# A change to a kernel

A Trainium2 kernel in Tile for eight cores. Each change is traced through the code before it is run; then its result is given, and at the end why.

## The inputs

From the reference program:

~~~python
D_MODEL = 1024
BATCH = 1
SEQ = 512
DEPTH = 2
CTX_LEN = 256
GRID_W = 64
HEAD_DIM = 64
N_HEADS_A = (D_MODEL // 2) // HEAD_DIM
N_KV_A = N_HEADS_A // 4
GQA_GROUP = N_HEADS_A // N_KV_A
WINDOW = 128
BLOCK = 128
BAND = BLOCK + 2 * WINDOW
CONV_CH = D_MODEL // 4
CONV_W = 3
DIFF_DIM = 32
N_HEADS_C = (D_MODEL // 4) // (2 * DIFF_DIM)
N_EXPERTS = 16
EXPERT_FF = D_MODEL
CAPACITY_FACTOR = 2
ROPE_THETA = 10000.0
EPS = 1e-6
NEG_INF = -1e30
A_Q = N_HEADS_A * HEAD_DIM
A_KV = N_KV_A * HEAD_DIM
C_QK = N_HEADS_C * 2 * DIFF_DIM
C_V = N_HEADS_C * 2 * DIFF_DIM
PROJ_SPLITS = (A_Q, A_KV, A_KV, CONV_CH, CONV_CH, CONV_CH, C_QK, C_QK, C_V)
PROJ_DIM = A_Q + 2 * A_KV + 3 * CONV_CH + 2 * C_QK + C_V
MIX_DIM = A_Q + CONV_CH + C_V
kernel_name = 'hybrid_parallel_heads_ec_moe_dit'
_drawn_inputs = setup_float32
def setup_float32(seed: int = 0) -> dict:
    key = jax.random.key(0)
    ks = jax.random.split(key, 20)
    D = D_MODEL
    f32 = jnp.float32
    def nrm(k, shape, s):
        return jax.random.normal(k, shape, f32) * s
    return {
        'x': nrm(ks[0], (BATCH, SEQ, D), 1.0),
        'c': nrm(ks[1], (BATCH, D), 1.0),
        'ctx': nrm(ks[2], (BATCH, CTX_LEN, D), 1.0),
        'c_ctx': nrm(ks[3], (D,), 1.0),
        'w_ada': nrm(ks[4], (DEPTH, D, 6 * D), 0.5 * D ** -0.5),
        'b_ada': nrm(ks[5], (DEPTH, 6 * D), 0.02),
        'norm1': 1.0 + nrm(ks[6], (DEPTH, D), 0.02),
        'norm2': 1.0 + nrm(ks[7], (DEPTH, D), 0.02),
        'w_in': nrm(ks[8], (DEPTH, D, PROJ_DIM), D ** -0.5),
        'w_out': nrm(ks[9], (DEPTH, MIX_DIM, D), MIX_DIM ** -0.5),
        'attn_sink': nrm(ks[10], (DEPTH, N_HEADS_A), 0.5),
        'conv_w': nrm(ks[11], (DEPTH, CONV_W, CONV_CH), CONV_W ** -0.5),
        'diff_lambda': nrm(ks[12], (DEPTH, 4, DIFF_DIM), 0.1),
        'diff_subln': 1.0 + nrm(ks[13], (DEPTH, 2 * DIFF_DIM), 0.02),
        'router': nrm(ks[14], (DEPTH, D, N_EXPERTS), D ** -0.5),
        'w_gate': nrm(ks[15], (DEPTH, N_EXPERTS, D, EXPERT_FF), D ** -0.5),
        'w_up': nrm(ks[16], (DEPTH, N_EXPERTS, D, EXPERT_FF), D ** -0.5),
        'w_down': nrm(ks[17], (DEPTH, N_EXPERTS, EXPERT_FF, D), EXPERT_FF ** -0.5),
        'norm_final': 1.0 + nrm(ks[18], (D,), 0.02),
    }
def setup_float32(seed=0):
    import zlib
    import numpy as np
    out = dict(_drawn_inputs(seed))
    spreads = {}
    factors = {'norm1': 5.367,
     'norm2': 6.235,
     'attn_sink': 8.0,
     'diff_subln': 190.915,
     'norm_final': 23.819,
     'diff_lambda': 2.739}
    for name, (base, spread) in spreads.items():
        noise = np.random.default_rng([zlib.crc32(name.encode()), seed]).standard_normal(out[name].shape)
        drawn = base * np.exp(spread * noise) if base else spread * noise
        out[name] = __import__('jax').numpy.asarray(drawn.astype(out[name].dtype))
    for name, factor in factors.items():
        out[name] = (out[name] * factor).astype(out[name].dtype)
    return out
def setup_inputs():
    return {k: jnp.asarray(v).astype(jnp.bfloat16) for k, v in setup_float32(0).items()}
~~~

## The kernel

This version passes the check below. Parts that the changes do not touch are left out, as marked.

~~~python
import math
from contextlib import ExitStack
import ml_dtypes
import numpy as np
import concourse.bass as bass
import concourse.tile as tile
from concourse import mybir
F32 = mybir.dt.float32
BF = mybir.dt.bfloat16
I32 = mybir.dt.int32
ALU = mybir.AluOpType
ACT = mybir.ActivationFunctionType
# ... lines 13 to 17 left out
NPBF = ml_dtypes.bfloat16
# ... lines 19 to 52 left out
def _constants():
# ... lines 54 to 81 left out
    selc = np.zeros((128, 14, 128), np.float32)
# ... lines 83 to 96 left out
    return dict(
# ... lines 98 to 102 left out
        selc=selc.reshape(128, 14 * 128).astype(NPBF),
        sel36=sel36.astype(NPBF),
    )
def kernel(tc, ins, outs):
# ... lines 107 to 111 left out
    V, A, PE, mm = nc.vector, nc.scalar, nc.tensor, nc.tensor.matmul
    def bc(ap, shape):
        return ap.to_broadcast(shape)
    with ExitStack() as es:
        es.enter_context(tc.manual_schedule(engines={mybir.EngineType.SP}))
        wp = es.enter_context(tc.sbuf_pool(name="wp", bufs=1))
        sp = es.enter_context(tc.sbuf_pool(name="sp", bufs=1))
        st = es.enter_context(tc.sbuf_pool(name="st", bufs=1))
        pp = es.enter_context(tc.psum_pool(name="pp", bufs=1))
        def ps(name, dt=F32):
            return pp.tile([128, 1024 if dt == F32 else 2048], dt, name=name, tag="ps", bufs=2)
        def pb(name, dt=F32):
            return pp.tile([128, 512 if dt == F32 else 1024], dt, name=name, tag="pb", bufs=4)
        def allgather(name, dst, src, pattern, kind="repeat", sizes=None):
            sizes = sizes or ({"a": 16} if "(b a)" in pattern else None)
            with tc.collective(replica_groups=G8, shared_outs=[dst], sems=1, stream=name) as cc:
                (s,) = cc.sems
                inc = cc.remote_dma_broadcast_einops(dst, src, remote_sem=s, **{kind: pattern}, sizes=sizes)
                return cc.wait_inc(s, inc, acquire=[dst])
        def pe_order():
            return tc.manual_schedule(engines={mybir.EngineType.PE})
        def warm(cnt, src=None):
# ... lines 134 to 139 stand in the diff
                mybir.DependencyInfo(mybir.DependencyClass.Sync, mybir.DependencyReason.DATA),
                reason=why,
            )
        chain, gates = [], {}
        def wload(o, i):
            d = nc.sync.dma_start(out=o, in_=i)
            if len(chain) >= DEPTH:
                after(d, chain[-DEPTH], "bounded weight stream")
            chain.append(d)
# ... lines 149 to 151 left out
        def load_ada(l):
            ts = []
            for h in range(2):
                t = wt(f"ada{l}{h}")[:, 0:3072].rearrange("p (k n) -> p k n", k=4)
# ... lines 156 to 164 left out
        def load_win(l, between=None):
# ... lines 166 to 207 left out
        def load_moe(l, ts, part):
            every = [
                (e, nm, h) for e in range(2)
                for nm, h in (("w_gate", 0), ("w_up", 0), ("w_gate", 1), ("w_up", 1), ("w_down", 0), ("w_down", 1))
            ]
            for e, nm, h in every[part]:
                t = wt(f"{nm}{l}{e}{h}")[:].rearrange("p (k n) -> p k n", k=4)
                for q in range(2):
                    wload(
                        t[:, 2 * q:2 * q + 2],
                        ins[nm][l, e, h * 512 + q * 256:h * 512 + q * 256 + 256, :].rearrange(
                            "(k p) n -> p k n", p=128
                        ),
                    )
                ts[nm, e, h] = t
        bfc = sp.tile([128, 396], BF, name="bfc")
# ... lines 224 to 234 stand in the diff
            (0, ins["b_ada"].rearrange("l (k p) -> (l k) p", p=128)),
            (12, ins["norm1"].rearrange("l (k p) -> (l k) p", p=128)),
            (28, ins["norm2"].rearrange("l (k p) -> (l k) p", p=128)),
            (44, ins["norm_final"].rearrange("(k p) -> k p", p=128)),
            (52, ins["conv_w"].rearrange("l j (k p) -> (l j k) p", p=128)),
        ):
            nc.gpsimd.dma_start(out=vrow[r0:r0 + src.shape[0], :], in_=src)
        nc.gpsimd.dma_start(out=vrow[64:66, 0:64], in_=ins["diff_subln"][:, :])
        nc.gpsimd.dma_start(out=vrow[64:66, 64:128], in_=ins["diff_subln"][:, :])
        sinkb = sp.tile([128, 16], BF, name="sinkb")
        lamb = sp.tile([128, 256], BF, name="lamb")
        nc.gpsimd.dma_start(out=sinkb[:], in_=ins["attn_sink"].rearrange("l h -> (l h)").partition_broadcast(128))
        nc.gpsimd.dma_start(out=lamb[:], in_=ins["diff_lambda"].rearrange("l a d -> (l a d)").partition_broadcast(128))
        epsb = sp.tile([128, 1], F32, name="epsb")
        V.memset(epsb[:], EPS)
        f32c = sp.tile([128, 384 + 64 + 96], F32, name="f32c")
        swA, swC, bd = (f32c[:, i * 128:(i + 1) * 128] for i in range(3))
        iota, ind = f32c[:, 384:448], f32c[0:2, 448:544]
        selc = sp.tile([128, 14, 128], BF, name="selc")
# ... lines 254 to 264 left out
        def load_selc():
            wload(selc[:].rearrange("p a b -> p (a b)"), cst["selc"][:, :])
        win = load_win(0, (load_consts, load_selc))
        wload(maskt[:], cst["mask"][bass.ds(pid, 1), :, :].rearrange("o p f -> (o p) f"))
        k0 = len(chain)
        for l in range(2):
            wload(rout[:, l], ins["router"][l].rearrange("(k p) e -> p k e", p=128))
        gates["wout0"] = chain[k0]
        wout = load_wout(0)
        wload(trib[:], cst["tri"][:, :])
# ... lines 275 to 288 stand in the diff
            return st.tile([128, 8, 96], BF, name="sq", tag="sq")
        def stat(sq, n):
            pss = pb("pss")
            for k in range(8):
                mm(pss[:, 0:n], ones, sq[:, k, 0:n], start=(k == 0), stop=(k == 7))
            return rsqrt(pss[:, 0:n], n, 1.0 / 1024)
        def stat_rows(sq, n):
            pss = pb("psr")
# ... lines 297 to 301 left out
        def scale_feat(dst, src, a_, n, k0, k1, op=ALU.mult):
# ... lines 303 to 311 left out
        def by_r(dst, src, r, a, b):
            V.tensor_tensor(dst[:, a:b], src[:, a:b], bc(r.unsqueeze(1), [128, b - a, 96]), ALU.mult)
        def norm_mod(md, first, sq):
# ... lines 315 to 317 left out
            else:
# ... lines 319 to 322 left out
                warm(10)
            for a, b in HALVES:
                if first:
                    scale_feat(h, h[:, a:b], md["A1"], 96, a, b)
                else:
                    by_r(h, h, r, a, b)
                scale_feat(h, h[:, a:b], md["B1"], 96, a, b, ALU.add)
                split(hh, hl, h, 96, a, b)
            return hh, hl
        def modulation_mm(l, ada):
            pm = pb(f"pm{l}")
            for k in range(8):
                for t in range(6):
                    mm(
                        pm[:, t * 4:t * 4 + 4], ada[k // 4][:, k % 4, t * 128:(t + 1) * 128],
# ... lines 338 to 344 stand in the diff
            V.tensor_tensor(mo[:], mo[:], pmv[:, :, 1], ALU.add)
            md = sp.tile([128, 8, 12], F32, name=f"md{l}")
# ... lines 347 to 354 stand in the diff
                a = sp.tile([128, 8, 2], F32, name=f"modA{l}{i}")
                V.tensor_scalar(a[:], mv[:, i * 8:i * 8 + 8, :], 1.0, None, ALU.add)
                V.tensor_tensor(a[:], a[:], bc(nt[:, l].unsqueeze(2), [128, 8, 2]), ALU.mult)
                Aa.append(a)
            return dict(
                A1=Aa[0], A2=Aa[1],
                B1=mv[:, 0:8, :], g1=mv[:, 16:24, :], B2=mv[:, 24:32, :], g2=mv[:, 40:48, :],
            )
        def router_bias(l, md):
            bh = sp.tile([128, 2, 8, 2], BF, name=f"bh{l}")
            V.tensor_copy(bh[:, 0], md["B2"])
            V.tensor_tensor(bh[:, 1], md["B2"], bh[:, 0], ALU.subtract)
            p1 = pb("pb1")
# ... lines 368 to 370 left out
            bw = sp.tile([2, 16], F32, name=f"bw{l}")
            V.tensor_copy(bw[:], p1[0:2, 0:16])
            p2 = pb("pb2")
            mm(p2[0:96, 0:16], ind, bw[:], start=True, stop=True)
            lb = sp.tile([96, 16], F32, name=f"lb{l}")
            V.tensor_copy(lb[:], p2[0:96, 0:16])
            md["lb"] = lb
# ... lines 378 to 383 stand in the diff
            V.tensor_copy(cT[:], pc0[:, 0:16])
            sg = sp.tile([128, 16], F32, name="sg")
            A.activation(sg[:], cT[:], ACT.Exp, scale=-1.0)
            V.tensor_scalar(sg[:], sg[:], 1.0, None, ALU.add)
            V.reciprocal(sg[:], sg[:])
            V.tensor_tensor(sg[:], sg[:], cT[:], ALU.mult)
            sT = sp.tile([128, 8, 2, 2], BF, name="sT")
# ... lines 391 to 401 stand in the diff
            V.tensor_copy(vT[:], pv_[:, 0:66])
            bT = vT[:, 0:12].rearrange("p (l t) -> p l t", l=2)
            n1T = vT[:, 12:28].rearrange("p (l k) -> p l k", l=2)
            n2T = vT[:, 28:44].rearrange("p (l k) -> p l k", l=2)
# ... lines 406 to 421 stand in the diff
        rowfc = sp.tile([128, 1], F32, name="rowfc")
        def small_rows():
            skv = sinkb[:].rearrange("p (l i h) -> p l i h", l=2, h=2)
            V.tensor_copy(sinkx[0:64], skv[0:64, :, :, 0])
            V.tensor_copy(sinkx[64:128], skv[64:128, :, :, 1])
            skc = sinkb[:, 0:8].rearrange("p (g h) -> p g h", g=2)
            for i in range(4):
                V.tensor_copy(sinkc[32 * i:32 * i + 32], skc[32 * i:32 * i + 32, :, i])
            lm = sp.tile([128, 2, 2, 32], F32, name="lm")
            lbv = lamb[:].rearrange("p (l a b d) -> p l a b d", l=2, a=2, b=2)
            lams = sp.tile([128, 2, 2], F32, name="lams")
            for l in range(2):
                V.tensor_tensor(lm[:, l], lbv[:, l, :, 0, :], lbv[:, l, :, 1, :], ALU.mult)
            V.tensor_reduce(lams[:], lm[:], AX.X, ALU.add)
            A.activation(lams[:], lams[:], ACT.Exp)
            for l in range(2):
                li = 0.8 - 0.6 * math.exp(-0.3 * l)
                V.memset(rowf[0:64, l:l + 1], 1.0)
                V.tensor_tensor(rowf[64:128, l:l + 1], lams[64:128, l, 1:2], lams[64:128, l, 0:1], ALU.subtract)
                V.tensor_scalar(rowf[64:128, l:l + 1], rowf[64:128, l:l + 1], -li, None, ALU.add)
                if l == 0:
                    for i in range(4):
                        s = slice(32 * i, 32 * i + 32)
                        if i % 2 == 0:
                            V.memset(rowfc[s], 1.0)
                        else:
                            V.tensor_tensor(rowfc[s], lams[s, 0, 1:2], lams[s, 0, 0:1], ALU.subtract)
                            V.tensor_scalar(rowfc[s], rowfc[s], -li, None, ALU.add)
        hal = sp.tile([128, 10, 8], F32, name="hal")
        V.memset(hal[:], 0.0)
        SA, SC = 64 ** -0.5, 32 ** -0.5
        def layer(l, md, win, wout, moe, gate_on_v, gate_on_h, mid, sq1):
            last = l == 1
# ... lines 455 to 460 left out
            def proj(o, w, nt=96):
                for k in range(8):
                    mm(o[:, 0:nt], w[:, k], hh[:, k, 0:nt], start=(k == 0), stop=False)
                    mm(o[:, 0:nt], w[:, k], hl[:, k, 0:nt], start=False, stop=(k == 7))
# ... lines 465 to 484 left out
            qf = st.tile([128, 6, 96], F32, name="qf", tag="ht")
            for i in range(2):
                proj(pq[:, 512 + i * 96:608 + i * 96], win[f"qC{i}"], n)
            A.activation(
                qf[:, 4:6, 0:n], pq[:, 512:704].rearrange("p (a b) -> p a b", a=2)[:, :, 0:n], ACT.Copy, scale=SC
            )
            kg = ((0, 1, 0), (1, 3, 2))
            prk = pb("prk")
            swap(prk, kf, kg)
            pvv = pb("pvv")
            for o, m, w in ((0, 128, win["vA"]), (128, 256, win["vC"])):
                for k in range(8):
                    mm(pvv[0:96, o:o + m], hh[:, k, :], w[:, k], start=(k == 0), stop=False)
                    mm(pvv[0:96, o:o + m], hl[:, k, :], w[:, k], start=False, stop=(k == 7))
            rotate(kf, prk, kg)
# ... lines 500 to 509 stand in the diff
                for z in range(2):
                    if i < 2:
                        mm(o, selc[:, 10 + i * 2 + z], k2[:, z, 0], start=(z == 0), stop=(z == 1))
                    else:
                        hd = i - 2
                        mm(o, selc[:, 4 + (hd % 2) * 2 + z], k2[:, z, 1 + hd // 2], start=(z == 0), stop=(z == 1))
            ks = st.tile([128, 6, 96], BF, name="ks", tag="ks")
            A.activation(ks[:, 0:3].rearrange("p a b -> p (a b)"), pks[0][:, 0:288], ACT.Copy)
            ks_done = V.tensor_copy(ks[:, 3:6].rearrange("p a b -> p (a b)"), pks[1][:, 0:288])
            kall = sp.tile([128, 8, 6, 96], BF, name=f"kall{l}", tag="big1")
            allgather(
                "k", kall[:].rearrange("p r t q -> p r (t q)"), ks[:].rearrange("p t q -> p (t q)"),
                "R p f -> S p R f",
            )
            vs = st.tile([96, 2, 384], BF, name="vs", tag="vs")
            after(A.activation(vs[:, 0], pvv[0:96, 0:384], ACT.Copy), ks_done, "keys first")
            V.tensor_tensor(vs[:, 1], pvv[0:96, 0:384], vs[:, 0], ALU.subtract)
            vall = sp.tile([128, 6, 2, 384], BF, name=f"vall{l}", tag="big2")
            vwait = allgather(
                "v", vall[:].rearrange("p b z f -> p b (z f)"), vs[:].rearrange("p z f -> p (z f)"),
                "R (b a) f -> S (R a) b f",
            )
            after(gate_on_v, vwait, "exchange first")
            qx = st.tile([128, 2, 6, 64], BF, name="qx", tag="qx")
            qc = st.tile([128, 2, 6, 32], BF, name="qc", tag="qc")
            def split_q(a, b):
                A.activation(qx[:, 0, a:b], qf[:, a:b, 0:64], ACT.Copy)
                V.tensor_tensor(qx[:, 1, a:b], qf[:, a:b, 0:64], qx[:, 0, a:b], ALU.subtract)
# ... lines 538 to 543 stand in the diff
                qf[:, 0:4, 0:n], pq[:, 0:384].rearrange("p (a b) -> p a b", a=4)[:, :, 0:n], ACT.Copy, scale=SA
            )
            prq = pb("prqC")
# ... lines 547 to 558 stand in the diff
                    for j in range(2):
                        o = (hd % 2) * 256 + z * 128 + j * 64
                        mm(psq[hd // 2][:, o:o + 64], selc[:, (hd % 2) * 2 + j], qx[:, z, 4 + hd // 2, :], start=True, stop=True)
# ... lines 562 to 567 stand in the diff
                    for hl_ in range(2):
                        o = (i % 2) * 256 + z * 128 + hl_ * 64
                        mm(psq[i // 2][:, o:o + 64], selc[:, 8 + hl_], qx[:, z, i, :], start=True, stop=True)
# ... lines 571 to 614 stand in the diff
                nm = st.tile([128, 1], F32, name="nm", tag="nm", bufs=4)
                V.tensor_reduce(nm[:], S[:, 0:ww], AX.X, ALU.max, negate=True)
                P = st.tile([128, 776], BF, name="P", tag="P", bufs=3)
                sm = st.tile([128, 1], F32, name="sm", tag="sm", bufs=4)
                A.activation(P[:, 0:ww], S[:, 0:ww], ACT.Exp, bias=nm[:], accum_out=sm[:])
                V.reciprocal(sm[:], sm[:])
                if rf is None:
                    V.tensor_scalar(P[:, 0:w], P[:, 0:w], sm[:], None, ALU.mult)
                else:
                    V.tensor_scalar(P[:, 0:w], P[:, 0:w], sm[:], rf, ALU.mult, ALU.mult)
                return P
            def flip(P, w):
                pt = pb("pt", BF)
                for b in range(w // 128):
                    PE.transpose(pt[:, b * 128:(b + 1) * 128], P[:, b * 128:(b + 1) * 128], ident)
# ... lines 630 to 632 left out
            def flip_sum(P, w, i2_):
                pt = pb("pt")
# ... lines 635 to 637 left out
                A.activation(PT[:, 0:w // 2], pt[:, 0:w // 2], ACT.Copy)
# ... lines 639 to 645 left out
                            dst, lhs(b0 + i, z), PT[:, i * pitch + c0:i * pitch + c1],
                            start=(i == 0 and z == 0), stop=(i == nbk - 1 and z == 1),
                        )
# ... lines 649 to 654 stand in the diff
                def score():
                    S = ps("S")
                    for z in range(2):
                        mm(S[:, 0:512], qsC[:, h, z, :], kv_[:, 2 + h, 0:4], start=(z == 0), stop=(z == 1))
                    for z in range(2):
                        mm(S[:, 512:768], qsC[:, h, z, :], kv_[:, 2 + h, 4:6], start=(z == 0), stop=(z == 1))
                    return S
                def values(PT):
                    if hp == 0:
                        poC[u] = pb("poC")
# ... lines 665 to 667 left out
                return (
                    score, lambda S: softmax_rows(S, 768, False, rowf[:, l:l + 1]),
                    lambda P: flip_sum(P, 768, i2), values,
                )
            def tile_Cc(u):
                def score():
                    S = pb("Sc")
# ... lines 675 to 693 left out
            def tile_A(i):
                g = i // 2
                def score():
                    S = ps("S")
# ... lines 698 to 714 left out
            def tile_Ac(g):
                def score():
                    S = pb("Sc")
# ... lines 718 to 732 left out
            def diff_norm():
# ... lines 734 to 745 left out
            def conv_out():
                hv = hal[:].rearrange("p r (c j) -> p r c j", c=2)
                for d0, j, off in ((0, 1, 0), (65, 0, 2), (66, 3, 0), (99, 2, 2)):
                    V.tensor_copy(
                        up[:, :, d0:d0 + 1],
# ... lines 751 to 754 left out
                for c in range(2):
                    nc.gpsimd.tensor_scalar(yc[:, c], up[:, c, 0:98], cvT[:, l, 0, c:c + 1], None, ALU.mult)
                    for j in (1, 2):
                        nc.gpsimd.tensor_scalar(yt[:, c], up[:, c, j:j + 98], cvT[:, l, j, c:c + 1], None, ALU.mult)
                        nc.gpsimd.tensor_tensor(yc[:, c], yc[:, c], yt[:, c], ALU.add)
                nc.gpsimd.tensor_tensor(gb[:, :, 0:64], yc[:, :, 0:64], gb[:, :, 0:64], ALU.mult)
                if not last:
                    nc.gpsimd.tensor_tensor(gb[:, :, 64:96], yc[:, :, 66:98], gb[:, :, 64:96], ALU.mult)
# ... lines 763 to 797 stand in the diff
                        out_mm(d, k, False, k == 3 and d == b - 1)
            gt = st.tile([128, 8, 96], F32, name="gt", tag="h")
            xa = st.tile([128, 8, 96], F32, name="xa", tag="xa")
            sq = new_sq()
            hh, hl = new_split()
            plg, pss = pb("plg"), pb("psr")
            for a, b in HALVES:
                pv = pox[:, a * 128:b * 128].rearrange("p (k t) -> p k t", k=4)
                scale_feat(gt, pv, md["g1"], n, a, b)
                V.tensor_tensor(xT[:, a:b, 0:n], xT[:, a:b, 0:n], gt[:, a:b, 0:n], ALU.add)
                square(sq, n, a, b)
                scale_feat(xa, xT[:, a:b], md["A2"], n, a, b)
# ... lines 810 to 816 left out
            r2 = rms_rows(pss, n)
            aff = st.tile([96, 16], F32, name="aff", tag="aff")
            V.scalar_tensor_tensor(aff[0:n], plg[0:n, 0:16], r2, md["lb"][0:n], ALU.mult, ALU.add)
# ... lines 820 to 822 left out
            A.activation(aff[0:n], aff[0:n], ACT.Exp, bias=lgm[0:n], accum_out=lgs[0:n])
            V.reciprocal(lgs[0:n], lgs[0:n])
            aff_done = V.tensor_scalar(aff[0:n], aff[0:n], lgs[0:n], None, ALU.mult)
            affc = sp.tile([128, nb, 2], F32, name=f"affc{l}")
            allgather("affc", affc[:], aff[0:n], "R (b a) (S e) -> S (R a) b e", "rearrange", {"a": 16, "e": 2})
            pht = pb("pht", BF)
# ... lines 829 to 835 stand in the diff
            if gate_on_h is not None:
                after(gate_on_h, hwait, "exchange first")
            apc = st.tile([128, 6, 2, 3], BF, name="apc", tag="apc")
            are = st.tile([128, 6, 2], F32, name="are", tag="are")
# ... lines 840 to 844 left out
            warm(6)
            pat = pb("pat", BF)
            PE.transpose(pat[0:6 * nb, 0:128], apc[:, 0:nb].rearrange("p b e k -> p (b e k)"), ident)
# ... lines 848 to 850 left out
            for e in range(2):
                ar = ps("ar")
                ars.append(ar)
                for b in range(nb):
                    mm(
                        ar[:, b * 128:(b + 1) * 128], bc(sel36[0:6 * nb, b * 2 + e:b * 2 + e + 1], [6 * nb, 128]),
# ... lines 857 to 863 stand in the diff
            def rank_of(e):
                rk = st.tile([128, 6], F32, name="rk", tag="rk", bufs=2)
                pcs = pb("pcs")
                mm(pcs[:, 0:nb], ident, nkb[:, 0:nb], start=True, stop=False)
# ... lines 868 to 895 left out
            ns = 64 if last else 96
            def gather(e):
# ... lines 898 to 917 left out
                if not last:
# ... lines 919 to 921 left out
                    V.tensor_tensor(
                        xs[:, 4:8, 64:96], pcx[:, 4:8], bc(md["B2"][:, 4:8, 1:2], [128, 4, 32]), ALU.add
                    )
                return xs
            acts = [st.tile([128, 8, 96], BF, name="act", tag="P", bufs=3) for _ in range(2)]
            def gate_up(e, xs, fh):
                pg, pu = pb("pg"), pb("pu")
                for f in range(4):
                    fc = (fh * 4 + f) * 128
                    for nm, pt_ in (("w_gate", pg), ("w_up", pu)):
                        for k in range(8):
                            mm(
                                pt_[:, f * 128:f * 128 + ns], moe[nm, e, k // 4][:, k % 4, fc:fc + 128],
                                xs[:, k, 0:ns], start=(k == 0), stop=(k == 7),
                            )
# ... lines 937 to 949 stand in the diff
                    for f in range(8):
                        mm(
                            py[0:ns, 0:512], acts[e][:, f, 0:ns],
                            moe["w_down", e, f // 4][:, f % 4, dh * 512:(dh + 1) * 512],
                            start=(f == 0), stop=(f == 7),
                        )
                    o = slice(dh * 512, dh * 512 + 512)
                    A.activation(YX[64 * e:64 * e + 64, o], py[0:64, 0:512], ACT.Copy)
                    if not last:
# ... lines 959 to 965 stand in the diff
            gate_up(0, xs0, 1)
            gate_up(1, xs1, 0)
            gate_up(1, xs1, 1)
            ox2 = ohx[:].rearrange("p b e s -> p b (e s)")
            oc2 = ohc[:].rearrange("p b e s -> p b (e s)")
            pgt = pb("pgt")
            for b in range(4):
                mm(pgt[:, 0:6], ox2[:, b, :], apv[:, b, :], start=(b == 0), stop=(b == 3))
            if not last:
# ... lines 975 to 977 left out
            for e in range(2):
                V.tensor_reduce(
                    gx[64 * e:64 * e + 64, 0:1], pgt[64 * e:64 * e + 64, 3 * e:3 * e + 3], AX.X, ALU.add
                )
                if not last:
                    V.tensor_reduce(
                        gx[32 * e:32 * e + 32, 1:2], pgt[32 * e:32 * e + 32, 8 + 3 * e:11 + 3 * e], AX.X, ALU.add
                    )
            pw = pb("pw", BF)
            for b in range(4):
                PE.transpose(pw[:, b * 128:(b + 1) * 128], ox2[:, b, :], ident)
            WX = st.tile([128, 512], BF, name="WX", tag="WX")
            V.tensor_scalar(WX[:], pw[:, 0:512], gx[:, 0:1], None, ALU.mult)
            if not last:
                pwc = pb("pwc", BF)
                for b in range(2):
# ... lines 994 to 1004 stand in the diff
                    mm(pc_[:, 0:512], YX[:, k * 128:(k + 1) * 128], WX[:], start=True, stop=True)
                    src = pc_[:, 0:512].rearrange("p (b r a) -> p b r a", b=4, r=8)
                    if k % 2 == 0:
                        A.activation(pdv[:, k - a, 0:4], src, ACT.Identity, scale=md["g2"][:, k, 0:1])
                    else:
                        V.tensor_scalar(pdv[:, k - a, 0:4], src, md["g2"][:, k, 0:1], None, ALU.mult)
                    if not last:
                        pd_ = pb("pd")
                        mm(pd_[:, 0:256], YC[:, k * 128:(k + 1) * 128], WC[:], start=True, stop=True)
                        src = pd_[:, 0:256].rearrange("p (b r a) -> p b r a", b=2, r=8)
                        if k % 2 == 1:
# ... lines 1016 to 1022 stand in the diff
                prcs.append(prc)
# ... lines 1024 to 1035 stand in the diff
            return sqn
        ada1 = load_ada(1)
        k0 = len(chain)
        load_moe(0, moe, slice(11, 12))
# ... lines 1040 to 1047 left out
        def prefetch():
            nxt["md"] = modulation(1, modulation_mm(1, ada1))
        sq1 = layer(0, md0, win, wout, moe, gates["wout0"], gates["late0"], prefetch, None)
        sqf = layer(1, nxt["md"], win1, wout1, moe1, moe1_first, None, lambda: None, sq1)
        t = st.tile([128, 8, 96], F32, name="ft", tag="h")
        fh, fl = new_split()
# ... lines 1054 to 1069 left out
~~~

## The check

Each version is built for the chip and then run in the instruction-level simulator with its race detector on. The run must end, and the outputs must be finite and agree with the reference within bounds. A version can fail by a data race, a semaphore race, a deadlock, NaN or inf, wrong values, a read of memory that it has not written, or a refusal by the build. The simulator fills memory that was never written with NaN and refuses most reads of bytes that still belong to an earlier tile. Tile gives a tile its slot at its first write; tiles of one tag take their slots in the order in which the code first writes them, while other ready work may be reordered; a deadlock over slots is found when the kernel is built.

## Change 1, to the kernel above

~~~diff
--- before.py
+++ after.py
@@ -134,6 +134,12 @@
             w = pb("warm")
             for _ in range(cnt):
                 mm(w[:, 0:512], ident, trib[:] if src is None else src, start=True, stop=True)
+        def nosync(later, earlier, why):
+            tc.add_manual_dep(
+                later.ins, earlier.ins.name,
+                mybir.DependencyInfo(mybir.DependencyClass.NoSync, mybir.DependencyReason.DATA),
+                reason=why,
+            )
         def after(later, earlier, why):
             tc.add_manual_dep(
                 later.ins, earlier.ins.name,
@@ -224,11 +230,13 @@
         nc.sync.dma_start(out=bfc[:], in_=cst["bfc"][:, :])
         ident, ones, i2, i2c, nkb = bfc[:, 0:128], bfc[:, 128:256], bfc[:, 256:320], bfc[:, 320:384], bfc[:, 384:396]
         crow = sp.tile([16, 128], BF, name="crow")
-        nc.scalar.dma_start(out=crow[0:8, :], in_=ins["c"][0].rearrange("(k p) -> k p", p=128))
-        nc.scalar.dma_start(out=crow[8:16, :], in_=ins["c_ctx"].rearrange("(k p) -> k p", p=128))
+        nc.gpsimd.dma_start(out=crow[0:8, :], in_=ins["c"][0].rearrange("(k p) -> k p", p=128))
+        nc.gpsimd.dma_start(out=crow[8:16, :], in_=ins["c_ctx"].rearrange("(k p) -> k p", p=128))
         xin = st.tile([96, 1024], BF, name="xin", tag="ht")
         nc.scalar.dma_start(out=xin[0:64, :], in_=ins["x"][0, :, :])
         nc.scalar.dma_start(out=xin[64:96, :], in_=ins["ctx"][0, :, :])
+        LN, EXP = "natural_log_exp_and_others", "exp_and_others"
+        A.preload_act_table_set(LN)
         ada = load_ada(0)
         vrow = sp.tile([66, 128], BF, name="vrow")
         for r0, src in (
@@ -275,14 +283,17 @@
         wload(sel36[:], cst["sel36"][:, :])
         moe = {}
         load_moe(0, moe, slice(0, 11))
+        table = []
         segs_all = ((0, 64, 0), (64, 96, 1))
         def rsqrt(v, n, scale, np_=128):
             y = st.tile([128, n], F32, name="rsy", tag="rsy", bufs=2)
             t = st.tile([128, n], F32, name="rst", tag="rst", bufs=2)
-            A.activation(t[0:np_], v, ACT.Ln, bias=epsb[0:np_], scale=scale)
+            ln = A.activation(t[0:np_], v, ACT.Ln, bias=epsb[0:np_], scale=scale)
+            if table:
+                nosync(ln, table[-1], "table")
             A.activation(y[0:np_], t[0:np_], ACT.Exp, scale=-0.5)
             return y[0:np_]
-        HALVES = ((0, 4), (4, 8))
+        HALVES, PARTS = ((0, 4), (4, 8)), ((0, 5), (5, 8))
         def square(sq, n, a, b):
             A.activation(sq[:, a:b, 0:n], xT[:, a:b, 0:n], ACT.Square)
         def new_sq():
@@ -338,7 +349,7 @@
                         sT[:, k].rearrange("p z s -> p (z s)"), start=(k == 0 and t == 0), stop=(k == 7 and t == 5),
                     )
             return pm
-        def modulation(l, pm, between=None):
+        def modulation(l, pm):
             pmv = pm[:, 0:24].rearrange("p (t z s) -> p t z s", z=2, s=2)
             mo = sp.tile([128, 6, 2], F32, name=f"mo{l}")
             V.tensor_tensor(mo[:], pmv[:, :, 0], bc(bT[:, l].unsqueeze(2), [128, 6, 2]), ALU.add)
@@ -347,8 +358,6 @@
             w = allgather("mod", md[:], mo[:].rearrange("p t s -> p (t s)"), "R p f -> S p R f")
             if l == 0:
                 after(gates["kk0"], w, "exchange first")
-            if between is not None:
-                between()
             mv = md[:].rearrange("p r (t s) -> p (r t) s", s=2)
             Aa = []
             for i, nt in ((1, n1T), (4, n2T)):
@@ -378,6 +387,14 @@
         with tc.manual_schedule(
             engines={mybir.EngineType.PE, mybir.EngineType.DVE, mybir.EngineType.Activation}
         ):
+            xT = sp.tile([128, 8, 96], F32, name="xT")
+            pxt = pb("pxt", BF)
+            for k in range(8):
+                PE.transpose(pxt[:, k * 96:(k + 1) * 96], xin[:, k * 128:(k + 1) * 128], ident[0:96, 0:96])
+            V.tensor_copy(xT[:].rearrange("p k t -> p (k t)"), pxt[:, 0:768])
+            sq0 = new_sq()
+            for a, b in HALVES:
+                square(sq0, 96, a, b)
             pc0 = pb("pc0", BF)
             PE.transpose(pc0[:, 0:16], crow[:, :], ident[0:16, 0:16])
             cT = sp.tile([128, 16], F32, name="cT")
@@ -391,11 +408,9 @@
             sgv = sg[:].rearrange("p (s k) -> p k s", s=2)
             V.tensor_copy(sT[:, :, 0], sgv)
             V.tensor_tensor(sT[:, :, 1], sgv, sT[:, :, 0], ALU.subtract)
-            xT = sp.tile([128, 8, 96], F32, name="xT")
-            pxt = pb("pxt", BF)
-            for k in range(8):
-                PE.transpose(pxt[:, k * 96:(k + 1) * 96], xin[:, k * 128:(k + 1) * 128], ident[0:96, 0:96])
-            V.tensor_copy(xT[:].rearrange("p k t -> p (k t)"), pxt[:, 0:768])
+            h0 = st.tile([128, 8, 96], F32, name="h", tag="h")
+            r0 = stat(sq0, 96)
+            by_r(h0, xT, r0, 0, 8)
             pv_ = pb("pvec", BF)
             PE.transpose(pv_[:, 0:66], vrow[:, :], ident[0:66, 0:66])
             vT = sp.tile([128, 66], F32, name="vT")
@@ -406,16 +421,9 @@
             nfT = vT[:, 44:52]
             cvT = vT[:, 52:64].rearrange("p (l j k) -> p l j k", l=2, j=3)
             slT = vT[:, 64:66]
-            sq0 = new_sq()
-            for a, b in HALVES:
-                square(sq0, 96, a, b)
-            h0 = st.tile([128, 8, 96], F32, name="h", tag="h")
             pm0 = modulation_mm(0, ada)
-            def first_scale():
-                r0 = stat(sq0, 96)
-                warm(14, ada[0][:, 0, 0:512])
-                by_r(h0, xT, r0, 0, 8)
-            md0 = modulation(0, pm0, first_scale)
+            warm(10, ada[0][:, 0, 0:512])
+            md0 = modulation(0, pm0)
         sinkx = sp.tile([128, 2, 4], BF, name="sinkx")
         sinkc = sp.tile([128, 2], BF, name="sinkc")
         rowf = sp.tile([128, 2], F32, name="rowf")
@@ -500,10 +508,7 @@
             k2 = st.tile([128, 2, 3, 96], BF, name="k2", tag="k2")
             A.activation(k2[:, 0], kf[:], ACT.Copy)
             V.tensor_tensor(k2[:, 1], kf[:], k2[:, 0], ALU.subtract)
-            pcv = ps("pcv")
-            def slot(p, i):
-                o = (i // 5) * 512 + (i % 5) * 96
-                return p[:, o:o + 96]
+            pcv = pb("pcv0"), pb("pcv1")
             pks = pb("pks0"), pb("pks1")
             for i in range(6):
                 o = pks[i // 3][:, (i % 3) * 96:(i % 3) * 96 + 96]
@@ -538,6 +543,9 @@
                 if not last:
                     A.activation(qc[:, 0, a:b], qf[:, a:b, 64:96], ACT.Copy)
                     V.tensor_tensor(qc[:, 1, a:b], qf[:, a:b, 64:96], qc[:, 0, a:b], ALU.subtract)
+            def cproj(i):
+                o = i * 96 if i < 5 else 0
+                proj(pcv[i // 5][:, o:o + 96], win[f"c{i}"], n)
             for h in range(4):
                 proj(pq[:, h * 96:h * 96 + 96], win[f"qA{h}"], n)
             A.activation(
@@ -547,12 +555,12 @@
             swap(prq, qf, ((4, 6, 2),))
             rotate(qf, prq, ((4, 6, 2),))
             split_q(4, 6)
+            cproj(0)
             prq = pb("prqA")
             swap(prq, qf, ((0, 4, 0),))
             rotate(qf, prq, ((0, 4, 0),))
             split_q(0, 4)
-            for i in range(2):
-                proj(slot(pcv, i), win[f"c{i}"], n)
+            cproj(1)
             psq = pb("psqC0"), pb("psqC1")
             for hd in range(4):
                 for z in range(2):
@@ -562,6 +570,7 @@
             qsC = st.tile([128, 4, 2, 128], BF, name="qsC", tag="scr0")
             A.activation(qsC[:, 0:2].rearrange("p a b c -> p (a b c)"), psq[0][:, 0:512], ACT.Copy)
             V.tensor_copy(qsC[:, 2:4].rearrange("p a b c -> p (a b c)"), psq[1][:, 0:512])
+            cproj(2)
             psq = pb("psqA0"), pb("psqA1")
             for i in range(4):
                 for z in range(2):
@@ -571,44 +580,9 @@
             qsA = st.tile([128, 4, 2, 128], BF, name="qsA", tag="scr1")
             A.activation(qsA[:, 0:2].rearrange("p a b c -> p (a b c)"), psq[0][:, 0:512], ACT.Copy)
             V.tensor_copy(qsA[:, 2:4].rearrange("p a b c -> p (a b c)"), psq[1][:, 0:512])
-            for i in range(2, 6):
-                proj(slot(pcv, i), win[f"c{i}"], n)
-            if not last:
-                psq = pb("psqx0"), pb("psqx1")
-                for hd in range(4):
-                    for z in range(2):
-                        for j in range(2):
-                            o = hd * 128 + z * 64 + j * 32
-                            mm(psq[0][:, o:o + 32], selc[:, (hd % 2) * 2 + j], qc[:, z, 4 + hd // 2, :], start=True, stop=True)
-                for g in range(2):
-                    for z in range(2):
-                        for q in range(4):
-                            o = g * 256 + z * 128 + q * 32
-                            mm(psq[1][:, o:o + 32], selc[:, 8 + q % 2], qc[:, z, 2 * g + q // 2, :], start=True, stop=True)
-                qsx = st.tile([128, 1024], BF, name="qsx", tag="vs")
-                A.activation(qsx[:, 0:512], psq[0][:, 0:512], ACT.Copy)
-                V.tensor_copy(qsx[:, 512:1024], psq[1][:, 0:512])
-                qsCc = qsx[:, 0:512].rearrange("p (h z m) -> p h z m", h=4, z=2)
-                qsAc = qsx[:, 512:1024].rearrange("p (g z m) -> p g z m", g=2, z=2)
-            cin = st.tile([128, 2, 96], F32, name="cin", tag="cin")
-            gb = st.tile([128, 2, 96], F32, name="gb", tag="gb")
-            up = st.tile([128, 2, 100], F32, name="up", tag="up")
-            hs = st.tile([128, 2, 4], F32, name="hs", tag="hs")
-            if last:
-                V.memset(up[:], 0.0)
-                V.memset(hs[:], 0.0)
-            A.activation(cin[:, :, 0:n], pcv[:, 0:192].rearrange("p (a b) -> p a b", a=2)[:, :, 0:n], ACT.Copy)
-            A.activation(gb[:, :, 0:n], pcv[:, 192:384].rearrange("p (a b) -> p a b", a=2)[:, :, 0:n], ACT.Copy)
-            for c, o in ((0, 384), (1, 512)):
-                for a, b, d in ((0, 64, 1), (64, 96, 67)):
-                    if a < n:
-                        V.tensor_tensor(up[:, c, d:d + b - a], pcv[:, o + a:o + b], cin[:, c, a:b], ALU.mult)
-            for i, j in ((0, 1), (1, 64), (2, 67), (3, 98)):
-                if not last or i < 2:
-                    V.tensor_copy(hs[:, :, i:i + 1], up[:, :, j:j + 1])
-            allgather("hal", hal[:, 1:9, :], hs[:].rearrange("p c j -> p (c j)"), "R p f -> S p R f")
             if l == 0:
-                small_rows()
+                with tc.issue_after(ks_done.ins):
+                    small_rows()
             kv_ = kall[:].rearrange("p r t (b a) -> p t b r a", a=16)
             def softmax_rows(S, w, sink, rf):
                 ww = w + 1 if sink else w
@@ -649,6 +623,44 @@
             yh = st.tile([128, 8, 96], BF, name="yh", tag="yh")
             yl = st.tile([128, 8, 96], BF, name="yl", tag="yl")
             yT = st.tile([128, 2, 96], F32, name="yT", tag="yT")
+            gb = st.tile([128, 2, 96], F32, name="gb", tag="gb")
+            up = st.tile([128, 2, 100], F32, name="up", tag="up")
+            if not last:
+                qsx = st.tile([128, 1024], BF, name="qsx", tag="vs")
+                qsCc = qsx[:, 0:512].rearrange("p (h z m) -> p h z m", h=4, z=2)
+                qsAc = qsx[:, 512:1024].rearrange("p (g z m) -> p g z m", g=2, z=2)
+            def conv_in():
+                for i in range(3, 6):
+                    cproj(i)
+                if not last:
+                    psq = pb("psqx0"), pb("psqx1")
+                    for hd in range(4):
+                        for z in range(2):
+                            for j in range(2):
+                                o = hd * 128 + z * 64 + j * 32
+                                mm(psq[0][:, o:o + 32], selc[:, (hd % 2) * 2 + j], qc[:, z, 4 + hd // 2, :], start=True, stop=True)
+                    for g in range(2):
+                        for z in range(2):
+                            for q in range(4):
+                                o = g * 256 + z * 128 + q * 32
+                                mm(psq[1][:, o:o + 32], selc[:, 8 + q % 2], qc[:, z, 2 * g + q // 2, :], start=True, stop=True)
+                    A.activation(qsx[:, 0:512], psq[0][:, 0:512], ACT.Copy)
+                    V.tensor_copy(qsx[:, 512:1024], psq[1][:, 0:512])
+                cin = st.tile([128, 2, 96], F32, name="cin", tag="cin")
+                hs = st.tile([128, 2, 4], F32, name="hs", tag="hs")
+                if last:
+                    V.memset(up[:], 0.0)
+                    V.memset(hs[:], 0.0)
+                A.activation(cin[:, :, 0:n], pcv[0][:, 0:192].rearrange("p (a b) -> p a b", a=2)[:, :, 0:n], ACT.Copy)
+                A.activation(gb[:, :, 0:n], pcv[0][:, 192:384].rearrange("p (a b) -> p a b", a=2)[:, :, 0:n], ACT.Copy)
+                for c, o in ((0, 384), (1, 0)):
+                    for a, b, d in ((0, 64, 1), (64, 96, 67)):
+                        if a < n:
+                            V.tensor_tensor(up[:, c, d:d + b - a], pcv[c][:, o + a:o + b], cin[:, c, a:b], ALU.mult)
+                for i, j in ((0, 1), (1, 64), (2, 67), (3, 98)):
+                    if not last or i < 2:
+                        V.tensor_copy(hs[:, :, i:i + 1], up[:, :, j:j + 1])
+                allgather("hal", hal[:, 1:9, :], hs[:].rearrange("p c j -> p (c j)"), "R p f -> S p R f")
             poC = {}
             def tile_C(h):
                 u, hp = h // 2, (h % 2) * 64
@@ -763,35 +775,46 @@
                 A.activation(yh[:, 4:6, 0:n], gb[:, :, 0:n], ACT.Copy)
                 V.tensor_tensor(yl[:, 4:6, 0:n], gb[:, :, 0:n], yh[:, 4:6, 0:n], ALU.subtract)
             C, CC, AA, AC = tile_C, tile_Cc, tile_A, tile_Ac
+            pox_ = []
+            def out_mm(d, k, start, stop):
+                if not pox_:
+                    pox_.append(ps("pox"))
+                w = wout[k][:, d * 128:(d + 1) * 128]
+                o = pox_[0][:, d * 128:d * 128 + n]
+                mm(o, w, yh[:, k, 0:n], start=start, stop=False)
+                mm(o, w, yl[:, k, 0:n], start=False, stop=stop)
+            def out_part(ks):
+                for k in ks:
+                    for d in range(8):
+                        out_mm(d, k, k == 4 and d % 4 == 0, False)
             if last:
                 order = [C(0), AA(0), C(1), AA(1), C(2), C(3), AA(2), AA(3)]
-                hooks = {2: conv_out, 7: diff_norm}
+                hooks = {3: conv_out, 6: diff_norm}
             else:
-                order = [C(0), AA(0), C(1), AA(1), C(2), CC(0), C(3), CC(1), AA(2), AC(0), AA(3), AC(1)]
-                hooks = {3: conv_out, 9: diff_norm}
+                order = [C(0), AA(0), C(1), AC(0), C(2), AA(1), CC(0), C(3), CC(1), AC(1), AA(2), AA(3)]
+                hooks = {5: conv_out, 10: diff_norm}
             T = len(order)
             Ss = {t: order[t][0]() for t in range(2)}
             PTs = {}
             for t in range(T):
                 P = order[t][1](Ss.pop(t))
+                if t == 0:
+                    conv_in()
                 if t + 2 < T:
                     Ss[t + 2] = order[t + 2][0]()
+                if t == T - 2:
+                    out_part((4, 5))
+                if t == T - 1:
+                    out_part((0, 1))
                 PTs[t] = order[t][2](P)
                 if t:
                     order[t - 1][3](PTs.pop(t - 1))
                 if t in hooks:
                     hooks[t]()
+            out_part((6, 7))
             order[T - 1][3](PTs.pop(T - 1))
             router_bias(l, md)
-            pox = ps("pox")
-            def out_mm(d, k, start, stop):
-                w = wout[k][:, d * 128:(d + 1) * 128]
-                o = pox[:, d * 128:d * 128 + n]
-                mm(o, w, yh[:, k, 0:n], start=start, stop=False)
-                mm(o, w, yl[:, k, 0:n], start=False, stop=stop)
-            for ki, k in enumerate((4, 5, 6, 7, 0, 1)):
-                for d in range(8):
-                    out_mm(d, k, ki == 0 and d % 4 == 0, False)
+            pox = pox_[0]
             for a, b in HALVES:
                 for k in (2, 3):
                     for d in range(a, b):
@@ -829,7 +852,11 @@
             for k in range(8):
                 PE.transpose(pht[0:n, k * 128:(k + 1) * 128], hh[:, k, 0:n], ident)
             ht = st.tile([96, 1024], BF, name="ht", tag="ht")
-            after(A.activation(ht[0:n, 0:512], pht[0:n, 0:512], ACT.Identity, scale=r2), aff_done, "router first")
+            hta = A.activation(ht[0:n, 0:512], pht[0:n, 0:512], ACT.Identity, scale=r2)
+            after(hta, aff_done, "router first")
+            to_tanh = A.preload_act_table_set(EXP)
+            nosync(to_tanh, hta, "table")
+            tanhs = []
             V.tensor_scalar(ht[0:n, 512:1024], pht[0:n, 512:1024], r2, None, ALU.mult)
             h2 = sp.tile([128, nb, 1024], BF, name=f"h2{l}", tag="big1")
             hwait = allgather("h2", h2[:], ht[0:n, :], "R (b a) c -> S (R a) b c")
@@ -857,7 +884,7 @@
                         apT[0:6 * nb], start=True, stop=True,
                     )
             mid()
-            warm(8)
+            warm(3)
             ohx = st.tile([128, 4, 2, 64], BF, name="ohx", tag="ohx")
             ohc = st.tile([128, 2, 2, 32], BF, name="ohc", tag="ohc")
             blocks = ((0, 4),) if last else ((0, 4), (4, 2))
@@ -937,13 +964,27 @@
                 av = pg[:, 0:512].rearrange("p (f t) -> p f t", f=4)[:, :, 0:ns]
                 uv = pu[:, 0:512].rearrange("p (f t) -> p f t", f=4)[:, :, 0:ns]
                 th = st.tile([128, 4, 96], F32, name="th", tag="PT", bufs=3)
-                A.activation(th[:, :, 0:ns], av, ACT.Exp, scale=-1.0)
-                V.tensor_scalar(th[:, :, 0:ns], th[:, :, 0:ns], 1.0, 3e38, ALU.add, ALU.min)
-                V.reciprocal(th[:, :, 0:ns], th[:, :, 0:ns])
-                V.tensor_tensor(th[:, :, 0:ns], th[:, :, 0:ns], av, ALU.mult)
-                V.tensor_tensor(acts[e][:, fh * 4:fh * 4 + 4, 0:ns], th[:, :, 0:ns], uv, ALU.mult)
+                t_ = A.activation(th[:, :, 0:ns], av, ACT.Tanh, scale=0.5)
+                tanhs.append(t_)
+                nosync(t_, to_tanh, "table")
+                V.scalar_tensor_tensor(th[:, :, 0:ns], th[:, :, 0:ns], 1.0, av, ALU.add, ALU.mult)
+                V.scalar_tensor_tensor(
+                    acts[e][:, fh * 4:fh * 4 + 4, 0:ns], th[:, :, 0:ns], 0.5, uv, ALU.mult, ALU.mult
+                )
             YX = st.tile([128, 1024], BF, name="YX", tag="ht")
             YC = st.tile([64, 1024], BF, name="YC", tag="vs")
+            def down_both():
+                for dh in range(2):
+                    py = ps("py")
+                    for f in range(8):
+                        for e in range(2):
+                            mm(
+                                py[64 * e:64 * e + 64, 0:512], acts[e][:, f, 0:64],
+                                moe["w_down", e, f // 4][:, f % 4, dh * 512:(dh + 1) * 512],
+                                start=(f == 0), stop=(f == 7),
+                            )
+                    A.activation(YX[:, dh * 512:dh * 512 + 256], py[:, 0:256], ACT.Copy)
+                    V.tensor_copy(YX[:, dh * 512 + 256:dh * 512 + 512], py[:, 256:512])
             def down(e):
                 for dh in range(2):
                     py = ps("py")
@@ -959,7 +1000,6 @@
                         V.tensor_copy(YC[32 * e:32 * e + 32, o], py[64:96, 0:512])
             rank_of(0)
             xs0 = gather(0)
-            warm(5)
             rank_of(1)
             gate_up(0, xs0, 0)
             xs1 = gather(1)
@@ -994,11 +1034,18 @@
                     PE.transpose(pwc[0:64, b * 128:(b + 1) * 128], oc2[:, b, :], ident)
                 WC = st.tile([64, 256], BF, name="WC", tag="WC")
                 V.tensor_scalar(WC[:], pwc[0:64, 0:256], gx[0:64, 1:2], None, ALU.mult)
-            down(0)
-            down(1)
+            to_ln = A.preload_act_table_set(LN)
+            for t_ in tanhs:
+                nosync(to_ln, t_, "table")
+            table.append(to_ln)
+            if last:
+                down_both()
+            else:
+                down(0)
+                down(1)
             prcs = []
-            for hf, (a, b) in enumerate(HALVES):
-                psd = sp.tile([128, 8, 4, n], BF, name=f"psd{l}{hf}", tag=("big2", "psd1")[hf])
+            for hf, (a, b) in enumerate(PARTS):
+                psd = sp.tile([128, 8, b - a, n], BF, name=f"psd{l}{hf}", tag=("big2", "psd1")[hf])
                 pdv = psd[:].rearrange("p r k (b a) -> p k b r a", a=16)
                 for k in range(a, b):
                     pc_ = pb("pc")
@@ -1016,7 +1063,7 @@
                             A.activation(pdv[:, k - a, 4:6], src, ACT.Identity, scale=md["g2"][:, k, 1:2])
                         else:
                             V.tensor_scalar(pdv[:, k - a, 4:6], src, md["g2"][:, k, 1:2], None, ALU.mult)
-                prc = sp.tile([128, 8, 4 * n], BF, name=f"prc{l}{hf}", tag=("big1", "prc1")[hf])
+                prc = sp.tile([128, 8, (b - a) * n], BF, name=f"prc{l}{hf}", tag=("big1", "prc1")[hf])
                 allgather(
                     f"comb{hf}", prc[:], psd[:].rearrange("p r k t -> p r (k t)"), "R p S f -> S p R f", "rearrange"
                 )
@@ -1024,12 +1071,12 @@
             warm(8)
             pac = ps("pac")
             sqn = new_sq()
-            for hf, (a, b) in enumerate(HALVES):
-                o = pac[:, hf * 512:hf * 512 + 4 * n]
+            for hf, (a, b) in enumerate(PARTS):
+                o = pac[:, hf * 512:hf * 512 + (b - a) * n]
                 for rr in range(8):
                     mm(o, ident, prcs[hf][:, rr, :], start=(rr == 0), stop=(rr == 7))
                 V.tensor_tensor(
-                    xT[:, a:b, 0:n], xT[:, a:b, 0:n], o.rearrange("p (k t) -> p k t", k=4), ALU.add
+                    xT[:, a:b, 0:n], xT[:, a:b, 0:n], o.rearrange("p (k t) -> p k t", k=b - a), ALU.add
                 )
                 square(sqn, n, a, b)
             region.close()
~~~

### Trace

1. Hunks in order.
 - `nosync` helper: NoSync edges.
 - `crow` loads move from the Activation queue to gpsimd; `preload_act_table_set(LN)` is added.
 - `rsqrt` gains an optional edge through `table`; `PARTS` is new.
 - `modulation` loses `between`. The prologue moves xT, sq0, stat and h0 earlier (pb tags pxt, pc0, pss, pvec, pm0, warm).
 - `pcv` changes from one ps tile to two pb tiles. `cproj` calls are spread out; the rest goes into `conv_in`, which also holds psqx, qsx, cin, hs and the hal gather.
 - `small_rows` goes under `issue_after`.
 - Head order and hooks change. `pox` (ps) is first written inside the loop.
 - `to_tanh`, the Tanh form of silu, `to_ln` and `down_both` are new; warm counts change.
 - The combine is split 5+3 instead of 4+4 (tags big2, psd1, big1, prc1).

2. Prologue under the manual schedule of PE, DVE and Activation. Is every operand written before it is read in that order?
 - `pxt` transposes read xin and ident, both DMA loaded. The DVE copy fills xT, then `square(sq0, ...)` reads all of xT.
 - `stat` reads `ones` from bfc and writes pss with k = 0..7, start at 0 and stop at 7. `rsqrt` reads `epsb`, memset above. `table = []` exists before the call and is empty, so no edge is added.
 - `by_r(h0, xT, r0, 0, 8)` follows. `vT` is copied before `modulation(0, pm0)` reads bT and n1T.
 - `warm(10, ada[0][:, 0, 0:512])` names ada, loaded earlier, and so does not need trib.
 - Six pb tiles pass through four slots: pxt is read before pvec is needed, pc0 before pm0 is needed. No engine waits on a later instruction of its own queue.

3. crow on gpsimd. Rows 0:8 and 8:16 are two DMAs from DRAM to SBUF of equal dtype, legal on that queue. The PE transpose of crow waits on both under Tile. Nothing else changes.

4. `pcv` columns. `o = i * 96 if i < 5 else 0` gives 0, 96, 192, 288, 384 in pcv[0], ending at 480 of 512, and 0 in pcv[1].
 - The readers take cin from 0:192, gb from 192:384, and the products from `(0, 384), (1, 0)` with `pcv[c]`. So c=0 reads i=4 and c=1 reads i=5. The columns match.
 - Each `proj` starts with `start=(k == 0)`. By the Trainium skill's PSUM page, that clears bits over the bank but leaves the data. cproj(0) is complete before cproj(1) starts and nobody adds to it afterwards, so the earlier sums survive.

5. pb slots, four in all. Can first writes lock up? The order is pks0, pks1, then prqC, pcv0, prqA, psqC0, psqC1, psqA0, psqA1, pcv1, psqx0, psqx1.
 - pcv0 is held from cproj(0) until conv_in; three slots rotate. psqA0 needs prqA's slot or psqC0's, and both are drained by ACT or DVE work that does not depend on psqA.
 - In conv_in the holders are pcv0, pcv1, psqx0, psqx1, exactly four. psqA0 and psqA1 are drained by the qsA copies, which precede the scores.
 - The next pb write after conv_in waits for copies and products that need these matmuls, cin and, for qsx, the release of vs, all of it written earlier. No cycle.

6. conv_in is called at t=0, after softmax of order[0] and before Ss[2]. Ss[0] and Ss[1] are C(0) and AA(0), both in ps. Does any score need qsx earlier? AC(0) is order index 3, its score is made at t=1, after conv_in. CC(0), index 6, is scored at t=4. qsx uses tag "vs": its first write follows vs, whose reader is the v gather; YC follows qsx. The order is consistent.
 `up` and `gb` now live in the layer's scope, so conv_out sees them. For l=1, `V.memset(up[:], 0.0)` and hs come before the partial writes. For l=0, all four hs columns are written.

7. Main loop, layer 0, T=12: C0, A0, C1, AC0, C2, A1, CC0, C3, CC1, AC1, A2, A3.
 - t=0: conv_in, score C1 once S(C0) is drained, flip C0.
 - t=1: score AC0 (pb), values C0 open poC0.
 - t=2: pb holds poC0, Sc(AC0), a flip tile and A0's output, four at most.
 - t=7: score AC1, with poC1, Sc(CC1) and C3's flip tile. The output of CC0, if a pb tile, takes the slot of a flip tile that is copied out by ACT or DVE without needing it. No cycle appears in the printed lines; the bodies of tile_Cc, tile_A and tile_Ac are left out.
 - t=10: S(A2) has gone to softmax, S(A3) holds the other ps slot, and pox takes the freed one. No S follows. The next printed ps tile is `ar`, after pox has been read.

8. Do out_part reads precede their producers? conv_out at hook 5 writes yh 4:6; `out_part((4, 5))` comes at t=10. `out_part((0, 1))` at t=11 precedes values of A2. A0, AC0 and A1 ran their values at t=2, 4 and 6. If chunk i is head pair i, as the k=(2,3) tail suggests, both chunks are complete; those writers are left out.
 diff_norm at hook 10 follows CC1's values at t=9, and `out_part((6, 7))` comes after the loop. For the last layer, C3 is index 5, its values run at t=6 just before hook 6, and A1 (index 3) has its values at t=4. conv_out at hook 3 precedes t=6.

9. pox flags: `k == 4 and d % 4 == 0` starts at d=0 (bank 0) and d=4 (bank 1) on the first k only. Other d find clear bits and overwrite; every later k adds. `k == 3 and d == b - 1` still stops. S(A3), still live, holds the other ps slot, thus other banks.

10. Tanh silu: (tanh(a/2)+1)·a, then times 0.5 times u. This equals a·sigmoid(a)·u. Each `scalar_tensor_tensor` has one PSUM tensor (av, then uv) and th in SBUF, which the PSUM page's one-PSUM-input rule allows. Order of tables: hta, then to_tanh, then every tanh, then to_ln, then later Ln. Layer 1's hta depends on a Ln that follows layer 0's to_ln, so the sets alternate correctly. The Trainium skill lists tanh in `exp_and_others` and both exp and ln in the LN set. No NoSync edge points backward.

11. `down_both`, l=1. For f=0 both halves start, e=0 in partitions 0:64 and e=1 in 64:128 of one bank. Does the second start erase the first group's bits? The PSUM page limits the cleared zone to the 32-partition quadrants written: 0–1 against 2–3. They stay independent. K=128, so both use the same row tiles.
 ACT reads columns 0:256 and DVE 256:512 of that bank; the hardware forbids overlap, but Tile's bank tracker orders two engines within a tensor. YX columns 0:1024 are all written over dh=0,1.

12. Combine. Part 0: psd is 8·5·96·2 = 7680 B, below vall's 9216 B in big2. prc0 is 7680 B below h2's 12288 B in big1. psd1 and prc1 fall from 6144 to 4608 B, so space shrinks.
 pac: 480 columns at 0 and 288 at 512, inside their banks. `k=b - a` matches 5 and 3; `pdv[:, k - a]` runs 0..4 and 0..2. Writers and readers use the same PARTS, and so do the squares.

13. `small_rows` under `issue_after(ks_done.ins)`: edges go to an instruction already traced, and rowf is written before softmax C reads it. The nosync arguments have the form of `after`. Win c3..c5 are now released after the first scores; the wt slots are left out, while mask and selc loads stand ahead of later loads on SP.

14. Weighing: no printed line shows a fault. The riskiest new access is the pair of interleaved groups in one bank in `down_both`, closed by `py[64 * e:64 * e + 64, 0:512]` on separate quadrants. Remaining doubt lies in pb slots within hidden head bodies. The forecast is that the version passes.

Verdict before the run: it passes the check (chance of passing: 80 in 100).

### Result

The version passed the check.

## Why change 1 passed

A near version read memory that it had not written, or went out of bounds:

~~~text
concourse.bass_interp.WorkerFailure: Worker process crashed during simulation: 1 (exit code 1), 5 (exit code 1), 6 (exit code 1), 8 (exit code 1)
Worker 1 raised RuntimeError: Attempt to read data for sbuf tensor sinkx_332 (id: 53) accessed memory that's uninitialized
(The other workers' errors are in this exception's `raised`, and on stderr.)
~~~

From that version to this one:

~~~diff
--- before.py
+++ after.py
@@ -581,4 +581,7 @@
             A.activation(qsA[:, 0:2].rearrange("p a b c -> p (a b c)"), psq[0][:, 0:512], ACT.Copy)
             V.tensor_copy(qsA[:, 2:4].rearrange("p a b c -> p (a b c)"), psq[1][:, 0:512])
+            if l == 0:
+                with tc.issue_after(ks_done.ins):
+                    small_rows()
             kv_ = kall[:].rearrange("p r t (b a) -> p t b r a", a=16)
             def softmax_rows(S, w, sink, rf):
@@ -659,7 +662,4 @@
                         V.tensor_copy(hs[:, :, i:i + 1], up[:, :, j:j + 1])
                 allgather("hal", hal[:, 1:9, :], hs[:].rearrange("p c j -> p (c j)"), "R p f -> S p R f")
-                if l == 0:
-                    with tc.issue_after(ks_done.ins):
-                        small_rows()
             poC = {}
             def tile_C(h):
~~~

The easiest place to break was where `small_rows` is called. It writes `sinkx`, `sinkc`, `rowf` and `rowfc`. In this version it stands after the `qsA` copies, before the tile functions are first called. `Ss = {t: order[t][0]() for t in range(2)}` then scores C(0) and AA(0), and the first softmax, with `rowf[:, l:l + 1]`, comes later still.

The near version called it as the last lines of `conv_in`. The loop runs `P = order[t][1](Ss.pop(t))` before `if t == 0: conv_in()`, so the scores of C(0) and AA(0) and the softmax of C(0) were all written ahead of `small_rows`. The softmax of C(0) reads `rowf` there by printed lines. The message names `sinkx` as uninitialized. Its reader is, by elimination, the score of AA(0), made before the loop: the printed score and softmax of C(0) name no `sinkx`. tile_A's body is left out, and the message names no instruction.

The deciding rule comes from the code and the message: a read written ahead of its tile's first write has no earlier writer to wait for, and the simulator refuses most such reads, this one included. `tc.issue_after(ks_done.ins)` only places the Vector instructions of `small_rows` behind `ks_done` and cannot supply a missing writer. Chip behaviour: not run.

The trace in hindsight. Step 13 decided it: "rowf is written before softmax C reads it" is true but closes the risk for `rowf` only; it omits `sinkx`, the tile in the message, which is safe here because the call also precedes the first scores.

Step 2 is false in "pxt is read before pvec is needed, pc0 before pm0 is needed" as a slot pairing: pxt, pc0, pss and pvec fill the four pb slots, so pm0 is the fifth and meets pxt's slot, and warm, the sixth, meets pc0's. Its conclusion stands.

Step 7's pb count at t=2 and step 8's "If chunk i is head pair i" rested on left-out head bodies. The pass settles both doubts for the build and the simulated values. The tile sizes, 7680 and 4608 bytes, and the pac widths, 480 and 288, recount correctly.

To carry over. When a setup block moves into a helper called inside a software-pipelined loop, list every tile it writes and check that every score, softmax or other instruction that reads one of them, including those issued before the loop, is written after that call.
